# A change to a kernel

A Trainium2 kernel in raw Bass. Each change is traced through the code before it is run; then its result is given, and at the end why.

## The inputs

From the reference program:

~~~python
D_MODEL = 1024
BATCH = 1
SEQ = 256
DEPTH = 2
HEAD_DIM = 64
NSA_HEADS = 6
NSA_KV_GROUPS = 2
NSA_REP = NSA_HEADS // NSA_KV_GROUPS
N_BRANCH = 3
CMP_LEN = 32
CMP_STRIDE = 16
CMP_HIDDEN = 2 * HEAD_DIM
SEL_BLOCK = 64
SEL_TOP_N = 16
WINDOW = 512
NSA_Q_BLOCK = 32
MLA_HEADS = 5
MLA_Q_RANK = 256
MLA_KV_RANK = 128
MLA_NOPE_DIM = 64
MLA_ROPE_DIM = 32
MLA_V_DIM = 64
ATTN_Q_BLOCK = 128
RET_HEADS = 5
RET_CHUNK = 128
ROPE_THETA = 500000.0
PARTIAL_ROPE_DIM = HEAD_DIM // 4
RET_THETA = 10000.0
D_FF = 4 * D_MODEL
NORM_EPS = 1e-6
NEG_INF = -1e30
FORCE_SCORE = 1e9
NSA_Q_W = NSA_HEADS * HEAD_DIM
NSA_KV_W = NSA_KV_GROUPS * HEAD_DIM
NSA_GATE_W = NSA_HEADS * N_BRANCH
MLA_OUT_W = MLA_HEADS * MLA_V_DIM
RET_W = RET_HEADS * HEAD_DIM
MIX_WIDTH = NSA_Q_W + MLA_OUT_W + RET_W
IN_SIZES = (NSA_Q_W, NSA_KV_W, NSA_KV_W, NSA_KV_W, NSA_KV_W, NSA_KV_W, NSA_KV_W, NSA_GATE_W,
            MLA_Q_RANK, MLA_KV_RANK, MLA_ROPE_DIM, RET_W, RET_W, RET_W, RET_W)
CTX_LEN = 256
def setup_inputs(seed=0):
    out = dict(first_inputs(seed))
    for name, value in second_inputs(seed + 1).items():
        if name != "x":
            out[name + "_2"] = value
    return out
def setup_inputs(seed=0):
    import zlib
    import numpy as np
    out = dict(_drawn_inputs(seed))
    spreads = {}
    factors = {'ln1_gain': 2.784,
     'cmp_pos_k': 8.0,
     'mla_q_norm': 8.0,
     'mla_kv_norm': 8.0,
     'ret_gn_gain': 6.633,
     'final_gain': 2.807,
     'ctx_2': 3.464,
     'ab_b_ada_2': 8.0,
     'ab_norm_g_2': 8.0,
     'ab_conv_b_2': 8.0,
     'ab_ln_g_2': 8.0,
     'ab_ln_b_2': 8.0,
     'ab_q_norm_g_2': 8.0,
     'ab_k_norm_g_2': 8.0,
     'cd_b_ada_2': 8.0,
     'cd_norm_g_2': 7.008,
     'cd_rpb_2': 8.0}
    for name, (base, spread) in spreads.items():
        noise = np.random.default_rng([zlib.crc32(name.encode()), seed]).standard_normal(out[name].shape)
        drawn = base * np.exp(spread * noise) if base else spread * noise
        out[name] = __import__('jax').numpy.asarray(drawn.astype(out[name].dtype))
    for name, factor in factors.items():
        out[name] = (out[name] * factor).astype(out[name].dtype)
    return out
~~~

## The kernel

This version passes the check below. Parts that the changes do not touch are left out, as marked.

~~~python
from contextlib import ExitStack, contextmanager
import numpy as np
import concourse.bass as bass
from concourse import mybir
F32 = mybir.dt.float32
F32R = mybir.dt.float32r
I32 = mybir.dt.int32
ALU = mybir.AluOpType
ACT = mybir.ActivationFunctionType
AX = mybir.AxisListType
P = 128
D = 1024
KC = D // P
SEQ = 256
# ... lines 15 to 28 left out
AHEAD = 2
PIECES = 4
PIECE = PART // PIECES
BANK = 512
NSA_H, NSA_G, NSA_R = 6, 2, 3
MLA_H, MLA_NOPE, MLA_PE, MLA_QK = 5, 64, 32, 96
# ... lines 35 to 63 left out
CTX_GLU = "ctx_glu"
# ... lines 65 to 73 left out
        self.engine, self.done, self.n = engine, done, 0
# ... lines 75 to 83 left out
    for key, name, at, n in uses:
        first[key], first_part[key] = len(halves), n_parts
        if key in ADA_AT:
# ... lines 87 to 104 left out
def build_program(nc, dram, out):
    plan, first, first_part = slab_plan()
    with ExitStack() as ctx:
# ... lines 108 to 112 left out
        mixed = sbuf("mixed", [P, 4, D])
        ident = sbuf("ident", [P, P])
        sums = sbuf("sums", [P, 96])
        rstd = sbuf("rstd", [P, 64])
# ... lines 117 to 123 left out
        scales = sbuf("scales", [P, 2, 2, KC])
# ... lines 125 to 132 left out
        banks = ctx.enter_context(nc.psum_tensor("banks", [P, 8, BANK], F32))
# ... lines 134 to 147 left out
        def load_half(sp, i):
# ... lines 149 to 160 left out
            sp.dma_start(ring[:, i % SLOTS, 0:width], dram[name][at, :, c0:c0 + width]).then_inc(
# ... lines 162 to 166 left out
        def load_behind(sp, key, n_slabs, halves=2):
# ... lines 168 to 183 left out
        def split_lo(dve, key, q):
            n = first_part[key] + q
            dve.wait_ge(hi_ready, n + 1)
            nc.vector.tensor_tensor(w_lo[:, n % PARTS, :], part_source(key, q), w_hi[:, n % PARTS, :].bitcast(F32),
                                    ALU.subtract).then_inc(part_ready, 1)
            if q % 2 == 1:
                dve.wait_ge(part_ready, n + 1)
                dve.sem_inc(half_used, 1)
# ... lines 192 to 218 left out
        def split_own(split, engine, key, q):
            if q >= (AHEAD if key in next_key.values() else 0):
                split(engine, key, q)
# ... lines 222 to 234 left out
        def adapt_products(pe, key, j, bank, signal=True):
# ... lines 236 to 248 left out
        def turn_conditions(rows, dst):
            for f in range(4):
                mm = nc.tensor.matmul(dst[:, 4 * f:4 * f + 4], rows[:, f * P:(f + 1) * P], select[:, 0:4],
                                      start=True, stop=True)
            return mm
        def add_biases(kind, s, turned, n=1):
# ... lines 255 to 262 left out
        def keep_busy(bank, n):
            for _ in range(n):
                nc.tensor.matmul(banks[:, bank, 0:P], ident[:], ident[:], start=True, stop=True)
# ... lines 266 to 286 left out
        def norm_programs(signals, hidden, tiles, scales, shifts=None, spare=None, load_rest=None, power=None, zeros=None,
                          behind=None):
            (squares_summed, norm_step, norm_rstd, scaled, scaled_too, x_turned, norm_high, norm_whole,
             norm_low) = signals
            T, per = len(tiles), len(scales)
            width = T * P
            span = width // per
            hi, lo = hidden
# ... lines 295 to 306 stand in the diff
                return groups[group_of[c]][-1] + 1
# ... lines 308 to 310 left out
            def square_on_vector():
# ... lines 312 to 315 left out
            def square_on_scalar():
                for n in others:
# ... lines 318 to 324 stand in the diff
                        nc.vector.scalar_tensor_tensor(out=lo[:, c, 0:width], in0=turned(c), scalar=scales[0][:, c:c + 1],
                                                       in1=hi[:, c, 0:width].bitcast(F32), op0=ALU.mult,
                                                       op1=ALU.subtract).then_inc(norm_low, 1)
                        if early_split is not None and c % 2 == 1:
# ... lines 329 to 350 stand in the diff
                if shifts is not None:
# ... lines 352 to 354 left out
                here = rstd[:, ROW_RSTD:ROW_RSTD + T]
# ... lines 356 to 360 left out
                last.then_inc(norm_rstd, 1)
            def on_scalar(act, early_split=None):
# ... lines 363 to 365 left out
                for c in range(KC):
                    act.wait_ge(x_turned, group_of[c] + 1)
                    for v in range(per):
                        cols = slice(v * span, (v + 1) * span)
                        shift = {} if shifts is None else {"bias": shifts[v][:, c:c + 1]}
                        nc.scalar.activation(hi[:, c, cols], turned(c)[:, cols],
                                             ACT.Copy if shifts is None else ACT.Identity,
                                             scale=scales[v][:, c:c + 1], **shift).then_inc(norm_high, 1)
# ... lines 374 to 377 left out
            def turn(group):
                for c in groups[group]:
                    for n, t in enumerate(tiles):
                        src = mixed if shifts is not None else x
                        mm = nc.tensor.transpose(turned(c)[:, n * P:(n + 1) * P], src[:, t, c * P:(c + 1) * P], ident[:])
                mm.then_inc(x_turned, 1)
            def low_here(pe, n_chunks):
                pe.wait_ge(norm_low, n_chunks)
            def on_tensor(pe):
                if load_rest is not None:
# ... lines 388 to 391 left out
                    for n, t in enumerate(tiles):
                        pe.wait_ge(x_tile_here[t], 16)
                        for c in range(KC):
                            mm = nc.tensor.transpose(turned(c)[:, n * P:(n + 1) * P], x[:, t, c * P:(c + 1) * P], ident[:])
                            if n == T - 1 and c == all_high(c) - 1:
                                mm.then_inc(x_turned, 1)
                    keep_busy(0, 6)
                    return
                for group in range(min(len(groups), 4 + alone // 2)):
                    turn(group)
# ... lines 402 to 415 stand in the diff
                if norm is not None and s == 0:
                    norm["before_pair"](pe, q)
# ... lines 418 to 421 left out
                for kk, t in ([(kk, t) for t in tiles for kk in range(2)] if by_tile else
                              [(kk, t) for kk in range(2) for t in tiles]):
                    k = 2 * q + kk
                    cols = slice(t * P, (t + 1) * P)
                    mm = multiply(banks[:, 4 * (s % 2) + t, 0:width], (hi[:, k, cols], lo[:, k, cols]),
                                  (wh[:, kk, 0:width], wl[:, kk, 0:width]), k == 0, k == KC - 1)
                    if by_tile and kk == 1 and t != tiles[-1]:
                        mm.then_inc(tile_done, 1)
# ... lines 430 to 436 stand in the diff
                if here is not None:
                    here(pe, q)
                pe.wait_ge(part_ready, first_part[key] + 4 * s + q + 1)
# ... lines 440 to 445 stand in the diff
                        right = (hi[:, k, 0:tokens], lo[:, k, 0:tokens])
                        if tokens == BANK:
                            mm = multiply(banks[:, bank0 + f, :], left, right, k == 0, k == KC - 1)
                        else:
                            mm = multiply(banks[:, bank0 + f // 2, (f % 2) * SEQ:(f % 2 + 1) * SEQ], left, right,
                                          k == 0 and f % 2 == 0, k == KC - 1, shares_bank=True)
                mm.then_inc(part_used, 1)
# ... lines 453 to 460 left out
        late_row = rstd_rows
        def copy_out(engine, dst, src, scale=None, bias=None):
# ... lines 463 to 471 left out
        def ctx_rows(signals, c0=2, known=False):
            row_sums, row_rstd = sums[:, c0:c0 + 2], rstd[:, c0:c0 + 2]
            ctx_summed, ctx_step, ctx_rstd, ctx_scaled, ctx_scaled_too = signals
            def on_gpsimd(pool):
                step = InOrder(pool, ctx_step)
                pool.wait_ge(ctx_summed, 2)
                step(nc.gpsimd.tensor_scalar(row_rstd, row_sums, 1.0 / D, EPS, ALU.mult, ALU.add))
                nc.gpsimd.tensor_tensor(row_rstd, row_rstd, minus_half[:, 2:4], ALU.pow).then_inc(ctx_rstd, 1)
# ... lines 480 to 485 stand in the diff
            def scale_on_scalar(act):
# ... lines 487 to 490 left out
            def scale_on_vector(dve):
# ... lines 492 to 495 left out
            def scaled(pe):
# ... lines 497 to 503 stand in the diff
            def chunk(c):
                return banks[:, (2, 3, 6, 7)[c // 2], c % 2 * SEQ:(c % 2 + 1) * SEQ]
            def turn():
                for c in range(KC):
                    for t in (2, 3):
                        mm = nc.tensor.transpose(chunk(c)[:, (t - 2) * P:(t - 1) * P],
                                                 mixed[:, t, c * P:(c + 1) * P], ident[:])
                    if c % 2 == 1:
                        mm.then_inc(ctx_turned, 1)
# ... lines 513 to 516 left out
            def lows(dve):
                for c in range(KC + 1):
# ... lines 519 to 525 left out
                    if c >= 1:
                        dve.wait_ge(ctx_whole, c)
                        nc.vector.tensor_tensor(lo[:, c - 1, at:at + SEQ], spare[:, (c - 1) % 2, :],
                                                hi[:, c - 1, at:at + SEQ].bitcast(F32),
                                                ALU.subtract).then_inc(ctx_low, 1)
# ... lines 531 to 536 left out
        def turned_attention(signals, units, buffers, finish_vector, finish_scalar):
            probs, probsT, nmax, total, inverse = buffers
            n_units = len(units)
            HELD, TURNED = len(probs), len(probsT)
            S, T = 0, 4
            TURN, VALUES, SCALE = 3, 5, 2
            SUMS = 6
            (scores_ready, max_ready, probs_ready, probs_scaled, probs_turned, turned_copied,
             values_ready, dve_step, y_ready, high_ready) = signals
            def tensor_programs(pe):
                def scores(i):
                    if i >= 3:
                        pe.wait_ge(probs_ready, i - 2)
                    pair = range(i, min(i + 2, n_units))
# ... lines 551 to 557 left out
                def turn(i):
                    pe.wait_ge(probs_scaled, i + 1)
                    if i >= 2:
                        pe.wait_ge(turned_copied, i - 1)
                    for c in range(units[i]["width"] // P):
                        mm = nc.tensor.transpose(banks[:, T + i % 2, c * P:(c + 1) * P],
                                                 probs[i % HELD][:, c * P:(c + 1) * P], ident[:])
                    mm.then_inc(probs_turned, 1)
                def values(i):
                    pair = range(i, min(i + 2, n_units))
                    pe.wait_ge(turned_copied, pair[-1] + 1)
# ... lines 569 to 583 left out
                def rest(turn_banks_free, beside):
                    for i in range(TURN, n_units + VALUES):
                        if i % 2 == 1 and i + 1 < n_units:
# ... lines 587 to 594 stand in the diff
                return begin, rest
            def vector_programs(dve):
# ... lines 597 to 646 left out
            def scalar_programs(act):
                def exponential(i):
# ... lines 649 to 654 left out
                    for r, (_, _, c0, n, _, _, _) in enumerate(units[i]["rows"]):
                        last = nc.scalar.activation(probs[i % HELD][:, c0:c0 + n], src[:, c0:c0 + n], ACT.Exp,
                                                    scale=-1.0, bias=nmax[:, i % SUMS, r:r + 1],
                                                    accum_out=total[:, i % SUMS, r:r + 1])
# ... lines 659 to 678 left out
        def project_features(key, hidden, fgT, qT, kT, v_rows, silu_z, fourier_y, tables, spare, tanh_z, load_bias, mask_bias,
                             norm_of, ctx_norm, fourier, attention, n_units):
            F, Q, K, V, Z = 0, 1, 2, 3, 4
# ... lines 682 to 685 left out
            with stage("evacuated", "bias_here", "tables_here", "gates_here", "tanh_ready", "channels_ready",
                       "gate_turned", "gate_biased", "ctx_added", "channels_copied", "tokens_ready", "tokens_copied", "product_ready",
# ... lines 688 to 690 left out
                    gate_turned, gate_biased, ctx_added, channels_copied, tokens_ready, tokens_copied, product_ready,
                    bias_masked, fourier_gated, fourier_high, *signals), nc.Block() as block:
# ... lines 693 to 703 stand in the diff
                    return banks[:, bank, half * SEQ:(half + 1) * SEQ]
                def halves_of(bank):
# ... lines 706 to 746 left out
                def _(pool):
                    right = slice(BANK, 2 * BANK)
                    for t in (2, 3):
                        nc.gpsimd.tensor_tensor(x[:, t, right], mixed[:, t, right], x[:, t, right],
                                                ALU.add).then_inc(ctx_added, 1)
                    norm["gpsimd"](pool)
                    rows["gpsimd"](pool)
# ... lines 754 to 760 stand in the diff
                    pe.wait_ge(evacuated, F + 1)
                    multiply_features(pe, key, K, hidden, BANK, chunks["here"])
# ... lines 763 to 765 left out
                    multiply_features(pe, key, Z, hidden, SEQ)
# ... lines 767 to 788 left out
                    def beside(i):
# ... lines 790 to 795 left out
                        if i in (15, 16):
                            pe.wait_ge(probs_ready, n_units - 3)
                            mix_tokens(i - 13, half_of(0, i - 15))
                        if i == 19:
                            pe.wait_ge(probs_ready, n_units - 1)
# ... lines 801 to 808 left out
                def _(act):
# ... lines 810 to 831 left out
                    for q in range(24):
# ... lines 833 to 839 stand in the diff
                            copy_products(q // 4 - 1)
                        if 5 <= q < 9:
# ... lines 842 to 856 left out
                def _(dve):
                    dve.wait_ge(half_used, first[key])
                    def early(pair):
                        if pair in (0, 2):
                            split_lo(dve, key, pair // 2 + 1)
                    norm["vector"](dve, early)
                    lows = chunks["lows"](dve)
                    masked = mask_bias(dve, bias_here, bias_masked)
# ... lines 865 to 873 stand in the diff
                            dve.wait_ge(gate_turned, 1)
                            add_biases(1, ADA_AT["cd_turn"][1], banks[:, GATE, 0:32], 2).then_inc(gate_biased, 1)
                        if 5 <= q < 9:
                            advance(lows, 4)
# ... lines 878 to 891 left out
        def out_project(key, turned_y, tiles, gates=None, ctx_hidden=None, spare=None, attended=None, own_squares=None):
            beside = ctx_hidden is not None
# ... lines 894 to 898 left out
            with stage("own_added", "own_squared", "own_step", "own_rstd", "gated", "tile_done", "turned_here", "gate_done", "high_ready",
# ... lines 900 to 913 left out
                def _(pe):
# ... lines 915 to 931 left out
                    for s in range(2):
                        multiply_slab(pe, key, s, turned_y, BANK, tiles, norm={"before_pair": here},
                                      behind=turn_ctx if beside and s == 0 else None,
# ... lines 935 to 985 left out
                def _(dve):
# ... lines 987 to 1003 left out
                    def low(g):
                        dve.wait_ge(high_ready, g + 1)
                        nc.vector.tensor_tensor(y_lo[:, 4 + g, :], gated_y[g], y_hi[:, 4 + g, :].bitcast(F32),
                                                ALU.subtract).then_inc(low_ready, 1)
                    if attended is None:
                        for g in range(4):
                            dve.wait_ge(high_ready, g + 1)
                            nc.vector.tensor_tensor(y_lo[:, 2 * g:2 * g + 2, :], rows_turned(g),
                                                    y_hi[:, 2 * g:2 * g + 2, :].bitcast(F32),
                                                    ALU.subtract).then_inc(low_ready, 1)
# ... lines 1014 to 1048 left out
        def attend(units, buffers, aside=None, aside_scalar=None):
            probs, probsT, nmax, total, inverse = buffers
            n_units = len(units)
            S, T, O = 0, 4, 6
            TURN, VALUES, WEIGH = 2, 4, 5
            SUMS = 6
# ... lines 1055 to 1072 left out
                    def turn(i):
                        pe.wait_ge(probs_ready, i + 1)
                        if i >= 2:
                            pe.wait_ge(turned_copied, i - 1)
                        for c in range(units[i]["width"] // P):
                            mm = nc.tensor.transpose(banks[:, T + i % 2, c * P:(c + 1) * P],
                                                     probs[:, i % 3, c * P:(c + 1) * P], ident[:])
                        mm.then_inc(probs_turned, 1)
# ... lines 1081 to 1177 left out
        def attend_by_feature(units, probs, probsT, finals, gate_chunk, aside, aside_scalar, next_key, burst):
# ... lines 1179 to 1181 left out
            S, T = 0, 4
            SCALE, TURN, VALUES = 2, 3, 8
            SUMS = 6
# ... lines 1185 to 1194 left out
            with stage("scores_ready", "max_ready", "probs_ready", "inverted", "scaled_vector", "scaled_pool",
# ... lines 1196 to 1209 left out
                def _(pe):
# ... lines 1211 to 1220 left out
                    def turn(i):
                        wait_scaled(pe, i)
                        if i >= 2:
                            pe.wait_ge(turned_copied, i - 1)
                        for c in range(0, BANK, P):
                            mm = nc.tensor.transpose(banks[:, T + i % 2, c:c + P], probs[i % HELD][:, c:c + P], ident[:])
                        mm.then_inc(probs_turned, 1)
                    def values(i):
# ... lines 1229 to 1231 left out
                        pair = (i, i + 2)
# ... lines 1233 to 1259 left out
                    for i in range(n_units + VALUES + 2):
# ... lines 1261 to 1268 left out
                        if i >= VALUES and i % 4 == 0 and i - VALUES < n_units:
                            values(i - VALUES)
                        if i >= VALUES and i % 4 == 2 and i - VALUES < n_units:
# ... lines 1272 to 1279 stand in the diff
                            adapt_products(pe, key, 0, ROWS[0])
# ... lines 1281 to 1386 left out
        def rope_steps(dve, step, v, cos, sin, half, temps):
            T, H = v.shape[1], v.shape[2]
# ... lines 1389 to 1581 left out
        def project_and_prepare(layer, hidden, widths, proj, four, cosT, sinT, gn_gain, branch, find_angles,
                                angles, norm_of, load_rest, zeros):
            key, n_slabs = ("w_in", layer), len(widths)
            temps = [four[:, i, :] for i in range(4)]
            with stage("evacuated", "dve_step", "pool_step", "sums_ready", "rstd_ready", "tanh_ready", "gain_here",
# ... lines 1587 to 1589 left out
                norm = norm_programs(signals, hidden, *norm_of, load_rest=load_rest, zeros=zeros)
                first_load = load_rest is not None
                def early(split, engine):
                    return (lambda q: split_own(split, engine, key, q)) if first_load else None
# ... lines 1594 to 1611 left out
                def _(act):
                    norm["scalar"](act, early(split_hi, act))
                    def copy_products(s):
                        if s < n_slabs - 1:
                            products_done(act, key, s)
                        act.wait_ge(norm["rstd"], 1)
# ... lines 1618 to 1643 left out
                def _(pool):
                    norm["gpsimd"](pool)
                    step = InOrder(pool, pool_step)
                    pool.wait_ge(sums_ready, 1)
                    step(nc.gpsimd.tensor_scalar(rstd[:, 0:4], sums[:, 0:4], EPS, None, ALU.add))
# ... lines 1649 to 1655 stand in the diff
                        a, b = table
                        view = proj[:, :, c0:c0 + n * d].rearrange("p t (h d) -> p t h d", h=n)
# ... lines 1658 to 1660 left out
                    def preparation():
# ... lines 1662 to 1681 left out
                        for t in range(TT):
                            for c0, n, k in ((CQ0, 256, t), (CKV0, P, TT + t)):
                                nc.vector.tensor_scalar(proj[:, t, c0:c0 + n], proj[:, t, c0:c0 + n], rstd[:, k:k + 1],
                                                        None, ALU.mult)
                                yield
                        yield from rotate(Q0, 12, HD, ROPE_P)
                    more = preparation()
# ... lines 1689 to 1696 stand in the diff
        def adapted(i):
            return ada_rows[:, i * BANK:(i + 1) * BANK]
# ... lines 1699 to 1732 left out
        def small_products(layer, turning, proj, latents, k2, flat, pos_of, kcT, vc, mla_q, mla_k, mla_v, cosT, sinT, four, gn_gain,
# ... lines 1734 to 1745 left out
            with stage("latents_turned", "latents_here", "tokens_turned", "heads_turned", "heads_copied",
# ... lines 1747 to 1757 left out
                def _(pe):
                    def turn(g, bank):
                        for j, src in enumerate(turning[g][0]):
                            mm = nc.tensor.transpose(banks[0:src.shape[-1], bank, j * P:(j + 1) * P], src, ident[:])
                        return mm
                    def turn_heads(g):
                        if g >= 2:
                            pe.wait_ge(heads_copied, g - 1)
                        turn(g, 5 + g % 2).then_inc(heads_turned, 1)
                    for bank, g in enumerate(LATENTS):
                        turn(g, bank).then_inc(latents_turned, 1)
                    turn(TOKENS, 2).then_inc(tokens_turned, 1)
# ... lines 1770 to 1798 left out
                    turn_conditions(adapted(0), banks[:, 7, :]).then_inc(turned, 1)
# ... lines 1800 to 1822 left out
                def _(dve):
# ... lines 1824 to 1855 left out
                    dve.wait_ge(turned, 1)
# ... lines 1857 to 1928 left out
        def compress_and_retain(layer, proj, fT, kcT, vc, cmp_add, cmp_keep, branch, decay, four, groups):
# ... lines 1930 to 1936 left out
            SCORES, TURNED, VALUES = 0, 7, 3
            HEADS = (0, 6, 7)
# ... lines 1939 to 1955 left out
            with stage("cmp_scores", "dve_step", "shifted", "exp_ready", "probs_ready", "probs_turned", "probs_copied",
# ... lines 1957 to 2014 left out
                def _(dve):
# ... lines 2016 to 2024 left out
                    nc.vector.tensor_tensor(s, s, sums[:, 0:N].unsqueeze(2).broadcast_to([P, N, N_CMP]),
                                            ALU.subtract).then_inc(shifted, 1)
# ... lines 2027 to 2060 left out
                    dve.wait_ge(turned, 1)
                    add_biases(0, 3 * layer + 1, banks[:, ADA_TURNED, 0:32], 2)
                @block.scalar
                def _(act):
# ... lines 2065 to 2068 left out
                    for t in range(TT):
                        nc.scalar.activation(sq[:, t, :], retained(t), ACT.Square).then_inc(squared, 1)
# ... lines 2071 to 2082 left out
        def feed_forward(layer, sb2, hidden, norm_of, ctx_hidden):
# ... lines 2084 to 2097 left out
            with stage("relu_ready", "square_ready", "high_ready", "u_ready", "tile_done", "weights_here", "weights_half",
# ... lines 2099 to 2195 left out
                def _(act):
# ... lines 2197 to 2229 left out
                    if beside:
# ... lines 2231 to 2239 left out
                        nc.scalar.activation(u_hi[:, FFN_GROUPS % 2, :, :].rearrange("p f s -> p (f s)"),
                                             mixed[:, 0, :], ACT.Square, scale=D ** -0.5,
                                             accum_out=sums[:, 4:5]).then_inc(gained_squared, 1)
# ... lines 2243 to 2245 left out
                        act.wait_ge(gained, 3)
                        act.wait_ge(two_rstd, 2)
# ... lines 2248 to 2254 stand in the diff
                        dve.wait_ge(high_ready, g + 1)
                        nc.vector.tensor_tensor(u_lo[:, g % 2, :, :], square[:], u_hi[:, g % 2, :, :].bitcast(F32),
                                                ALU.subtract).then_inc(u_ready, 1)
# ... lines 2258 to 2265 left out
                    if beside:
                        dve.wait_ge(weights_here, 16)
# ... lines 2268 to 2275 stand in the diff
                        split_ahead(split_lo, dve, CTX_GLU)
# ... lines 2277 to 2283 stand in the diff
                        if not beside and i == 2:
                            dve.wait_ge(loaded, n_loaded[0])
                            rows["square_vector"]()
                        split_own(split_lo, dve, key, 4 * i + PARTS)
# ... lines 2288 to 2291 left out
                    dve.wait_ge(norm["rstd"], 1)
# ... lines 2293 to 2320 left out
        def project_and_norm(key, turned_y, tiles, gate, gain, squares, last_chunk, last_fourier):
# ... lines 2322 to 2324 left out
            with stage("gain_here", "gated", "added", "tile_done", "squared", "pool_step", "rstd_ready", "gained",
# ... lines 2326 to 2330 left out
                gate_chunk, high_chunk, low_chunk = last_chunk
# ... lines 2332 to 2349 left out
                        multiply_slab(pe, key, s, turned_y, BANK, tiles, norm={"before_pair": here},
                                      tile_done=tile_done if s else None)
                @block.scalar
                def _(act):
# ... lines 2354 to 2359 left out
                    for s in range(2):
                        for t in tiles:
                            act.wait_ge(added, 2 * s + t + 1)
                            nc.scalar.activation(squares[:, 2 * s + t, :], x[:, t, s * BANK:(s + 1) * BANK], ACT.Square, scale=D ** -0.5,
                                                 accum_out=means[:, 2 * s + t:2 * s + t + 1]).then_inc(squared, 1)
# ... lines 2365 to 2380 left out
                def _(dve):
# ... lines 2382 to 2398 left out
                    for q in range(8):
                        split_own(split_lo, dve, key, q)
                        if q == 2:
                            dve.wait_ge(y_high, 1)
                            low_chunk().then_inc(y_low, 1)
# ... lines 2404 to 2418 left out
        def second_block(shared_hidden, free_shared):
            with ExitStack() as local:
# ... lines 2421 to 2529 left out
                with scope("cd") as sb2:
# ... lines 2531 to 2550 left out
                    def mask_bias(dve, bias_here, bias_masked):
                        dve.wait_ge(bias_here, 16 * 2 * TT * D_HEADS)
                        for i in range(0, TT * D_HEADS, 4):
                            here = bias[:, i:i + 4, :].rearrange("p h (r c) -> p (h r) c", c=GRID_W)
                            nc.vector.tensor_tensor(here, col_mask[:].unsqueeze(1).broadcast_to(
                                [P, 4 * ROWS, GRID_W]), here, ALU.subtract).then_inc(bias_masked, 1)
# ... lines 2557 to 2596 left out
                    def low_chunk(k):
                        return nc.vector.tensor_tensor(y_lo[:, 4 + k, :], y_attend[:, k, :],
                                                       y_hi[:, 4 + k, :].bitcast(F32), ALU.subtract)
# ... lines 2600 to 2651 left out
        def project_and_convolve(key, hidden, proj, uT, conv_w, conv_b, head_gains, axial, gained, gain_cols,
# ... lines 2653 to 2658 left out
            Q, KV, N_KV = 2, 3, 2 * B_KV * HD
# ... lines 2660 to 2665 left out
            with stage("evacuated", "tanh_ready", "glu_ready", "zeroed", "tap_done", "weights_here", "weights_half",
# ... lines 2667 to 2673 left out
                    nc.sbuf_tensor("ab_whole", [P, 2, SEQ], F32) as spare, \
                    nc.sbuf_tensor("ab_tanh", [P, 2 * SEQ], F32) as tanh, \
                    nc.sbuf_tensor("ab_squares", [P, HD], F32) as squares, nc.Block() as block:
# ... lines 2677 to 2712 left out
                def multiply_keys_and_gates(pe):
                    hi, lo = hidden
# ... lines 2715 to 2729 left out
                def multiply_last_gates(pe):
                    hi, lo = hidden
# ... lines 2732 to 2760 left out
                    adapt_products(pe, "cd_heads", 1, HEAD_ROWS_BANKS[1])
                    keep_busy(BUSY_BANK, 6)
# ... lines 2763 to 2769 stand in the diff
                    pe.wait_ge(glu_ready, 2)
                    multiply_keys_and_gates(pe)
                    pe.wait_ge(evacuated, 4)
                    multiply_features(pe, key, KV + 1, hidden, BANK)
# ... lines 2774 to 2776 left out
                def _(act):
# ... lines 2778 to 2789 left out
                    for q in range(4 * n_slabs):
# ... lines 2791 to 2813 left out
                        for i in range(max(n0, 0), min(n0 + HEADS_A_PART, 4 * H)):
                            n = squares_in_order[i]
                            c0 = AB_Q0 + n % H * HD
                            nc.scalar.activation(squares[:], proj[:, n // H, c0:c0 + HD], ACT.Square,
                                                 accum_out=sums[:, n:n + 1]).then_inc(sums_ready, 1)
# ... lines 2819 to 2830 left out
                    for half in range(2):
                        c = slice(2 * half, 2 * half + 2)
                        nc.scalar.activation(mixed[:, c, BANK:2 * BANK], conv_y[:, c, :],
                                             ACT.Square).then_inc(squared, 1)
# ... lines 2835 to 2840 left out
                        keep_adapted(act, "cd_heads", j, HEAD_ROWS_BANKS[j], head_rows[:, j, :])
# ... lines 2842 to 2848 stand in the diff
                            out=uT[:, 2 * s:2 * s + 2, CONV_PAD:CONV_PAD + SEQ],
# ... lines 2850 to 2862 left out
                    nc.vector.tensor_scalar(conv_w, conv_w, 0.5, None, ALU.mult).then_inc(weights_half, 1)
# ... lines 2864 to 2870 stand in the diff
                            add_biases(1, 0, banks[:, 3, 0:32], 2)
# ... lines 2872 to 2913 left out
        HEADS = B_HEADS + B_KV
# ... lines 2915 to 2925 left out
        def rotate_own_heads(dve, proj, gained, heads_step, heads_rotated):
            half = HD // 2
            width = HEADS * half
# ... lines 2929 to 2964 left out
    cols = [c for pair in NSA_PAIRS for h in pair for c in range(h * HD, (h + 1) * HD)]
# ... lines 2966 to 2969 left out
    per = MLA_NOPE + HD
# ... lines 2971 to 3005 left out
    cols = list(range(AB_Q0))
# ... lines 3007 to 3064 left out
~~~

## The check

Each version is built for the chip and then run in the instruction-level simulator with its race detector on. The run must end, and the outputs must be finite and agree with the reference within bounds. A version can fail by a data race, a semaphore race, a deadlock, NaN or inf, wrong values, a read of memory that it has not written, or a refusal by the build. The simulator fills memory that was never written with NaN and refuses most reads of bytes that still belong to an earlier tile.

## Change 1, to the kernel above

~~~diff
--- before.py
+++ after.py
@@ -295,12 +295,12 @@
             mine = [n for n in range(T) if n % 2 == 0]
             others = [n for n in range(T) if n % 2 == 1]
             shared = BANK // width
-            alone = 2 if shifts is None and shared == 2 else 0
+            alone = 2 if shared == 2 else 0
             groups = [[c] for c in range(alone)] + [list(range(c, c + shared)) for c in range(alone, KC, shared)]
             group_of = {c: i for i, group in enumerate(groups) for c in group}
             def turned(c):
                 if c < alone:
-                    return banks[:, 2 + c, 0:width]
+                    return banks[:, 2 + c, BANK - width:BANK]
                 c -= alone
                 return banks[:, 4 + c // shared % 4, c % shared * width:(c % shared + 1) * width]
             def all_high(c):
@@ -318,7 +318,7 @@
                     t = tiles[n]
                     nc.scalar.activation(mixed[:, t, :], x[:, t, :], ACT.Square,
                                          accum_out=sums[:, n:n + 1]).then_inc(squares_summed, 1)
-            def on_vector(dve, early_split=None, behind_first=None):
+            def on_vector(dve, early_split=None, behind_first=None, ahead_of_squares=None):
                 if shifts is None:
                     for c in range(KC):
                         dve.wait_ge(norm_high, all_high(c))
@@ -329,22 +329,34 @@
                             early_split(c // 2)
                         if behind_first is not None and c == 1:
                             behind_first()
+                    if ahead_of_squares is not None:
+                        ahead_of_squares()
                     if early_split is None:
                         square_on_vector()
                     return
+                def whole_chunk(c):
+                    if c >= 2:
+                        dve.wait_ge(norm_low, c - 1)
+                    for v in range(per):
+                        cols = slice(v * span, (v + 1) * span)
+                        nc.vector.tensor_scalar(spare[:, c % 2, cols], turned(c)[:, cols], scales[v][:, c:c + 1],
+                                                shifts[v][:, c:c + 1], ALU.mult, ALU.add).then_inc(norm_whole, 1)
+                def low_chunk(c):
+                    dve.wait_ge(norm_whole, per * (c + 1))
+                    nc.vector.tensor_tensor(lo[:, c, 0:width], spare[:, c % 2, :],
+                                            hi[:, c, 0:width].bitcast(F32), ALU.subtract).then_inc(norm_low, 1)
                 for c0 in range(0, KC, 2):
-                    dve.wait_ge(norm_high, per * (c0 // shared + 1) * shared)
-                    for c in (c0, c0 + 1):
-                        if c >= 2:
-                            dve.wait_ge(norm_low, c - 1)
-                        for v in range(per):
-                            cols = slice(v * span, (v + 1) * span)
-                            nc.vector.tensor_scalar(spare[:, c % 2, cols], turned(c)[:, cols], scales[v][:, c:c + 1],
-                                                    shifts[v][:, c:c + 1], ALU.mult, ALU.add).then_inc(norm_whole, 1)
-                    for c in (c0, c0 + 1):
-                        dve.wait_ge(norm_whole, per * (c + 1))
-                        nc.vector.tensor_tensor(lo[:, c, 0:width], spare[:, c % 2, :],
-                                                hi[:, c, 0:width].bitcast(F32), ALU.subtract).then_inc(norm_low, 1)
+                    if c0 < alone:
+                        for c in (c0, c0 + 1):
+                            dve.wait_ge(norm_high, per * (c + 1))
+                            whole_chunk(c)
+                            low_chunk(c)
+                    else:
+                        dve.wait_ge(norm_high, per * (c0 // shared + 1) * shared)
+                        for c in (c0, c0 + 1):
+                            whole_chunk(c)
+                        for c in (c0, c0 + 1):
+                            low_chunk(c)
                     if early_split is not None:
                         early_split(c0 // 2)
             def on_gpsimd(pool):
@@ -402,14 +414,17 @@
                 if behind is not None:
                     behind()
                 elif shifts is not None:
-                    keep_busy(0, 8)
+                    keep_busy(0, 3)
+            def before_chunk(pe, k):
+                low_here(pe, k + 1)
             def before_pair(pe, q):
                 low_here(pe, 2 * q + 2)
                 if shared == 1 and q < 2:
                     turn(4 + 2 * q)
                     turn(5 + 2 * q)
             return {"sync": loads, "vector": on_vector, "gpsimd": on_gpsimd, "scalar": on_scalar,
-                    "square_vector": square_on_vector, "square_scalar": square_on_scalar, "tensor": on_tensor, "before_pair": before_pair, "rstd": norm_rstd}
+                    "square_vector": square_on_vector, "square_scalar": square_on_scalar, "tensor": on_tensor, "before_pair": before_pair,
+                    "before_chunk": before_chunk, "rstd": norm_rstd}
         def multiply_slab(pe, key, s, hidden, width, tiles, norm=None, behind=None, tile_done=None):
             hi, lo = hidden
             for q in range(4):
@@ -430,7 +445,7 @@
                 mm.then_inc(part_used, 1)
                 if behind is not None:
                     behind(q)
-        def multiply_features(pe, key, s, hidden, tokens, here=None, bank0=None):
+        def multiply_features(pe, key, s, hidden, tokens, here=None, bank0=None, chunk_here=None):
             hi, lo = hidden
             bank0 = 4 * (s % 2) if bank0 is None else bank0
             for q in range(4):
@@ -440,6 +455,8 @@
                 wh, wl = part(key, 4 * s + q)
                 for kk in range(2):
                     k = 2 * q + kk
+                    if chunk_here is not None:
+                        chunk_here(pe, k)
                     for f in range(4):
                         cols = slice(f * P, (f + 1) * P)
                         left = (wh[:, kk, cols], wl[:, kk, cols])
@@ -480,6 +497,10 @@
             def square_on_scalar():
                 nc.scalar.activation(mixed[:, 3, :], x[:, 3, :], ACT.Square,
                                      accum_out=row_sums[:, 1:2]).then_inc(ctx_summed, 1)
+            def square_both_on_scalar():
+                nc.scalar.activation(mixed[:, 2, :], x[:, 2, :], ACT.Square,
+                                     accum_out=row_sums[:, 0:1]).then_inc(ctx_summed, 1)
+                square_on_scalar()
             def square_on_vector():
                 nc.vector.tensor_tensor_reduce(mixed[:, 2, :], x[:, 2, :], x[:, 2, :], 1.0, 0.0, ALU.mult,
                                                ALU.add, row_sums[:, 0:1]).then_inc(ctx_summed, 1)
@@ -497,7 +518,7 @@
                 pe.wait_ge(ctx_scaled, 1)
                 pe.wait_ge(ctx_scaled_too, 1)
             return {"gpsimd": on_gpsimd, "square_scalar": square_on_scalar, "square_vector": square_on_vector,
-                    "scale_scalar": scale_on_scalar, "scale_vector": scale_on_vector, "scaled": scaled}
+                    "square_both": square_both_on_scalar, "scale_scalar": scale_on_scalar, "scale_vector": scale_on_vector, "scaled": scaled}
         def ctx_chunks(signals, hidden, at, scale, shift, spare):
             ctx_turned, ctx_high, ctx_whole, ctx_low = signals
             hi, lo = hidden
@@ -587,8 +608,9 @@
                             scores(i + 1)
                         if i == TURN:
                             turn_banks_free()
-                        if i < n_units + TURN:
+                        if i % 2 == 1 and i < n_units + TURN:
                             turn(i - TURN)
+                            turn(i - TURN + 1)
                         beside(i)
                         if i % 2 == 1 and i >= VALUES:
                             values(i - VALUES)
@@ -693,11 +715,13 @@
                 own_signals, signals = signals[0:len(TURNED_SIGNALS)], signals[len(TURNED_SIGNALS):]
                 probs_ready = own_signals[TURNED_SIGNALS.index("probs_ready")]
                 rows, chunks = ctx_rows(signals[0:5]), ctx_chunks(signals[5:9], hidden, SEQ, *ctx_norm, spare)
-                GATE = 3
-                def turn_gates():
+                GATE = 7
+                def turn_first_gates():
                     turn_conditions(turn_row, banks[:, GATE, 0:16])
-                    turn_conditions(late_row, banks[:, GATE, 16:32]).then_inc(gate_turned, 1)
-                norm = norm_programs(signals[9:], hidden, *norm_of, spare=spare, behind=turn_gates)
+                def turn_last_gates(pe, q):
+                    if q == 1:
+                        turn_conditions(late_row, banks[:, GATE, 16:32]).then_inc(gate_turned, 1)
+                norm = norm_programs(signals[9:], hidden, *norm_of, spare=spare, behind=turn_first_gates)
                 def z_banks(s):
                     return banks[:, 4 * (s % 2):4 * (s % 2) + 2, :]
                 def half_of(bank, half):
@@ -754,7 +778,7 @@
                 @block.tensor
                 def _(pe):
                     norm["tensor"](pe)
-                    multiply_features(pe, key, F, hidden, SEQ, norm["before_pair"])
+                    multiply_features(pe, key, F, hidden, SEQ, turn_last_gates, chunk_here=norm["before_chunk"])
                     rows["scaled"](pe)
                     chunks["turn"]()
                     multiply_features(pe, key, Q, hidden, SEQ)
@@ -833,7 +857,7 @@
                         split_own(split_hi, act, key, q)
                         if q == 2:
                             act.wait_ge(ctx_added, 2)
-                            rows["square_scalar"]()
+                            rows["square_both"]()
                         if q == 3:
                             rows["scale_scalar"](act)
                         if q >= 5 and q % 4 == 1:
@@ -865,9 +889,6 @@
                     for q in range(24):
                         if q != AHEAD:
                             split_own(split_lo, dve, key, q)
-                        if q == 2:
-                            dve.wait_ge(ctx_added, 2)
-                            rows["square_vector"]()
                         if q == 3:
                             rows["scale_vector"](dve)
                         if q == 2:
@@ -1272,8 +1293,11 @@
                             values(i - VALUES - 1)
                         if i == TURN + 1:
                             pe.wait_ge(groups_summed, 2)
-                        if TURN <= i < n_units + TURN:
+                        if TURN <= i <= TURN + 1:
                             turn(i - TURN)
+                        if i > TURN + 1 and i % 2 == 1 and i < n_units + TURN:
+                            turn(i - TURN)
+                            turn(i - TURN + 1)
                         if i == TURN:
                             spread_roots()
                         if i == TURN + 2:
@@ -1649,7 +1673,8 @@
                     nc.gpsimd.tensor_tensor(rstd[:, 0:4], rstd[:, 0:4], minus_half[:, 0:4], ALU.pow).then_inc(rstd_ready, 1)
                 @block.vector
                 def _(dve):
-                    norm["vector"](dve, early(split_lo, dve), None if first_load else lambda: split_lo(dve, key, 1))
+                    norm["vector"](dve, early(split_lo, dve), None if first_load else lambda: split_lo(dve, key, 1),
+                                   None if first_load else lambda: split_lo(dve, key, AHEAD))
                     step = InOrder(dve, dve_step)
                     sq = four[:, 0, :]
                     def rotate(c0, n, d, table):
@@ -1689,8 +1714,8 @@
                     angle_steps = find_angles(dve, step, angles_ready) if layer == 0 else iter(())
                     if first_load:
                         norm["square_vector"]()
-                    for q in range(4 if first_load else 0, 4 * n_slabs):
-                        split_own(split_lo, dve, key, q)
+                    for q in range(4 if first_load else AHEAD + 1, 4 * n_slabs):
+                        split_lo(dve, key, q)
                         advance(angle_steps, 0 if q < 6 else 3)
                         advance(more, 0 if q < 11 else 2 if q < 14 else 3)
                     advance(more)
@@ -2248,7 +2273,8 @@
                         nc.scalar.activation(mixed[:, 0, :], mixed[:, 0, :], ACT.Copy, scale=rstd[:, 4:5])
                 @block.vector
                 def _(dve):
-                    norm["vector"](dve, None, lambda: split_lo(dve, CTX_GLU if beside else key, 1))
+                    norm["vector"](dve, None, lambda: split_lo(dve, CTX_GLU if beside else key, 1),
+                                   lambda: split_lo(dve, CTX_GLU if beside else key, AHEAD))
                     def activate(g):
                         dve.wait_ge(relu_ready, g + 1)
                         nc.vector.tensor_tensor(square[:], relu[:], relu[:], ALU.mult).then_inc(square_ready, 1)
@@ -2268,8 +2294,8 @@
                         nc.vector.tensor_scalar(ctx_w, ctx_w, 0.5, None, ALU.mult).then_inc(weights_half, 1)
                         dve.wait_ge(weights_half, 1)
                         taps = convolution_taps(ctx_uT, convolved_ctx, ctx_w, feats2[:, 32:36], tap_done, glu_ready)
-                        for q in range(8):
-                            split_own(split_lo, dve, CTX_GLU, q)
+                        for q in range(AHEAD + 1, 8):
+                            split_lo(dve, CTX_GLU, q)
                             if q == 5:
                                 dve.wait_ge(zeroed, 2)
                                 ctx_gate(0)
@@ -2277,7 +2303,8 @@
                         ctx_gate(1)
                     for i in range(2 * FFN_GROUPS):
                         for q in range(PARTS):
-                            split_own(split_lo, dve, key, 4 * i + q)
+                            if beside or 4 * i + q != AHEAD:
+                                split_own(split_lo, dve, key, 4 * i + q)
                             advance(taps, 2)
                         if i >= 1 and FFN_ORDER[i - 1][0] == "w_up":
                             activate(FFN_ORDER[i - 1][1])
@@ -2763,7 +2790,7 @@
                 @block.tensor
                 def _(pe):
                     norm["tensor"](pe)
-                    multiply_features(pe, key, 0, hidden, SEQ, norm["before_pair"])
+                    multiply_features(pe, key, 0, hidden, SEQ, chunk_here=norm["before_chunk"])
                     multiply_features(pe, key, 1, hidden, SEQ)
                     pe.wait_ge(glu_ready, 1)
                     multiply_slab(pe, key, Q, hidden, BANK, tiles)
@@ -2842,7 +2869,7 @@
                 @block.vector
                 def _(dve):
                     split_lo(dve, key, 0)
-                    norm["vector"](dve, lambda pair: split_lo(dve, key, 1) if pair == 0 else None)
+                    norm["vector"](dve, lambda pair: split_lo(dve, key, pair // 2 + 1) if pair in (0, 2) else None)
                     def gate(s):
                         dve.wait_ge(tanh_ready, s + 1)
                         nc.vector.scalar_tensor_tensor(
@@ -2864,7 +2891,8 @@
                     dve.wait_ge(weights_half, 1)
                     taps = convolution_taps(uT, convolved, conv_w, conv_b, tap_done, glu_ready)
                     for q in range(4 * n_slabs):
-                        split_own(split_lo, dve, key, q)
+                        if q != AHEAD:
+                            split_own(split_lo, dve, key, q)
                         if q == 5:
                             dve.wait_ge(zeroed, 2)
                         if q == 5:
~~~

### Trace

1. Hunks in order.
(a) `norm_programs`: `alone` becomes 2 for every norm with shared == 2. Chunks 0 and 1 move to columns `BANK - width:BANK` of banks 2 and 3.
(b) `on_vector`: new `ahead_of_squares`; in the shifted path, chunks below `alone` are handled one at a time. Semaphores norm_high, norm_whole, norm_low; buffer `spare`.
(c) `keep_busy` goes from 8 to 3; new `before_chunk`.
(d) `multiply_features` gets `chunk_here`.
(e) New `square_both_on_scalar`: mixed[:, 2], sums, ctx_summed.
(f) `turned_attention.rest`: two turns per odd step.
(g) `project_features`: GATE 3 to 7, gates turned in two places, `chunk_here`, both squares on Scalar.
(h) `attend_by_feature`: two turns per odd step above TURN + 1.
(i) `project_and_prepare` and `feed_forward`: the low split of part AHEAD moves ahead of the squares.
(j) `project_and_convolve`: `chunk_here`, part 2 split at pair 2.

2. Group arithmetic in (a), width 256. shared = 2, alone = 2, so groups are [0],[1],[2,3],[4,5],[6,7]: five. `range(min(len(groups), 4 + alone // 2))` = 5, so all are turned up front. Banks: chunk 0 in 2, chunk 1 in 3, both at 256:512; chunks 2,3 in bank 4; 4,5 in 5; 6,7 in 6. Bank 7 is free. Width 512: shared = 1, alone = 0, unchanged.

3. Is `before_chunk`, which never calls `turn`, used with shared == 1? `low_chunk` pairs `lo[:, c, 0:width]` with `spare[:, c % 2, :]`. `ab_whole` is [P, 2, SEQ], bound as `spare`, which gives width 256. For `project_features` the first slab takes SEQ tokens and the context is placed at SEQ, so 256 also. Nothing is left unturned.

4. Collisions between Scalar and Vector on turned banks. c = 0: Vector waits norm_high >= per, when Scalar has finished bank 2 and moved to bank 3. c = 1: waits 2*per; Scalar is then on bank 4. c0 = 2: per*(1+1)*2 = 4*per, Scalar done with bank 4. c0 = 6: 8*per. The PSUM rule in the Trainium skill (two engines in one bank and quadrant collide) is respected. Spare slots: c = 0 and 1 use slots 0 and 1; c = 2 waits norm_low 1; c = 7 waits 6. Each `low_chunk(c)` waits norm_whole per*(c+1). Counts agree.

5. PE with `before_chunk`: chunk k waits norm_low k+1, which names chunks 0..k in Vector order. Parts: low part 1 comes after pair 0, part 2 after pair 2. PE part 0 needs only chunks 0 and 1, so no cycle. The last wait is norm_low 8, after which banks 2, 3 and 6 have no readers; the context transposes into 2, 3, 6, 7 follow it.

6. Bank 3 in `project_and_convolve`: `add_biases(1, 0, banks[:, 3, 0:32], 2)` reads columns 0:32. The norm now writes 256:512 of that bank. If the conditions were turned in an earlier stage, do transposes destroy them? The Trainium skill (PSUM page) states that a `first_mm` clears bits, not data, over the bank; the values stay. The Vector read follows its own norm waits, so PE's transposes are finished. Their writer is in left-out lines, but the chosen columns do not meet them.

7. GATE 7. `turn_first_gates` writes columns 0:16 after the transposes; `turn_last_gates` writes 16:32 at q == 1 and raises gate_turned. Its start flag clears bits of a finished group only. PE completes matmuls in order, so one increment covers both halves. Vector at q == 2 waits gate_turned 1; PE reaches q == 1 after part 0 and chunks 0 and 1, all issued earlier. The slab writes banks 0 and 1. Bank 7 is next written by `chunks["turn"]`, behind `rows["scaled"]`, which needs ctx_scaled_too from Vector at q == 3, after the bias reads. Ordered.

8. `square_both`: Scalar at q == 2 waits ctx_added 2, so Pool's reads of mixed[:, 2:4, right] and writes of x are over. It writes sums columns 2 and 3 and raises ctx_summed twice; Pool waits 2. The removed Vector block took its own ctx_added wait and one increment with it, so the total is still 2. Vector's scale follows the row rstd through Pool, so its touch of mixed tile 3 is behind Scalar's. The sum carries no scale in either form, and `1.0 / D` is applied by Pool.

9. Splits. In `project_and_prepare`: q = 1 at c == 1, q = 2 ahead of the squares, then 3 onwards; each once. With first_load the loop starts at 4, where split_own equals split_lo. In `feed_forward`: beside, CTX_GLU goes 1, 2, then 3..7; not beside, the key skips 4*i+q == 2. `project_and_convolve`: 0, 1, 2, skip 2, then 3. The line `4 * i + PARTS` suggests PARTS = 3, so part 3 stays after them and slots 0..2 hold parts 0..2 relative to the key.

10. Can waiting on hi_ready for part 2 before the squares form a cycle? Scalar would have to wait for norm rstd before its own split of part 2. `copy_products` carries that wait and concerns finished slabs, later than part 2. For `feed_forward` and `project_and_convolve` the Scalar lines are left out. `project_features` already splits low part 2 inside its norm in the passing version.

11. (f), TURN 3. i = 3: turns 0, 1; i = 5: 2, 3; i = 7: 4, 5. For n_units even, the last is i = n+1: n-2, n-1. The units appear as TT times heads, hence even. At i = 7, turn(5) waits probs_scaled 6 and turned_copied 4. `values(2)` in the same step also needs turned_copied 4, and unit 5's scores were issued at i = 3. Copy 3 needs at most the values of unit 1, issued at i = 5. A cycle would need Vector to wait for step-7 values before scaling unit 5; those lines are left out.

12. (h). i = 3: turn 0; i = 4: turn 1; i = 5: 2, 3; i = 9: 6, 7; n even ends at i = n+1. No repeat, no gap. At i = 9, turn(7) waits turned_copied 6, so copy 5 must complete with only values(0), pair (0, 2), issued at i = 8; values(1), pair (1, 3), comes at i = 10. With four turned buffers, copy 5 would need unit 1 and hang; with five or more it would not. The buffer count is left out. At i = 13, turn(11) needs copy 9: with five buffers that is unit 4, issued at i = 12, fine. The preserved single turns at TURN and TURN + 1 keep `groups_summed` and `spread_roots` in their places.

13. Weighing. Printed counts, banks and part indices all close. The open points are the probsT depth in step 12, the Vector waits in step 11 and the Scalar order in step 10, all possible deadlocks on unseen lines. The riskiest new access is the norm's use of banks 2 and 3, closed by `banks[:, 2 + c, BANK - width:BANK]` together with `dve.wait_ge(norm_high, per * (c + 1))`. The forecast is a pass, with deadlock as the main alternative.

Verdict before the run: it passes the check (chance of passing: 76 in 100).

### Result

The version passed the check. It also gave the right result on a Trainium2 chip.

## Why change 1 passed

A near version failed with a data race:

~~~text
PsumBankConflict: PSUM bank conflict (core 0): PE WRITE(banks) and the earlier DVE READ(banks) both use PSUM bank 7, partitions 0-31, and nothing orders them: the earlier instruction is DVE instruction #1281 and engine PE is only synchronized with DVE instructions through #1280.
Prior Instruction I-12031 : DVE TensorTensor wait:S[gate_turned_16]>=1 out=[dt.float32@ada_set+80:[[96, 128], [1, 16]]] in=[dt.float32@banks_set+3584:[[4096, 128], [4, 8], [1, 2]], dt.float32@feats2_set+52:[[68, 128], [1, 8], [0, 2]]] op=AluOpType.add  update:S[gate_biased_16]++1
[cut]
~~~

From that version to this one:

~~~diff
--- before.py
+++ after.py
@@ -892,4 +892,5 @@
                         if q == 3:
                             rows["scale_vector"](dve)
+                        if q == 2:
                             dve.wait_ge(gate_turned, 1)
                             add_biases(1, ADA_AT["cd_turn"][1], banks[:, GATE, 0:32], 2).then_inc(gate_biased, 1)
~~~

The place where it could most easily have broken is PSUM bank 7 in `project_features`. With `GATE = 7`, Vector's `add_biases` reads `banks[:, GATE, 0:32]`, and `chunk(c)` in `ctx_chunks` later has PE transpose into banks 2, 3, 6 and 7. PE starts those transposes after `rows["scaled"](pe)`, whose `pe.wait_ge(ctx_scaled_too, 1)` is, by the order the message reports, its wait on Vector's scaling; the line that raises it is left out. That wait protects the bias read only if the read is issued ahead of the increment.

Here the read stands under `if q == 2:`, one trip before `rows["scale_vector"](dve)` at `q == 3`. The near version lacked this `if q == 2:`, so the read followed the scaling at `q == 3`. Its message names the bank 7 read as DVE instruction #1281 and says PE is synchronized only through #1280; #1280 is likely the scaling. The read offset, 3584 elements, is 7 × 512.

The rule comes from the message and the Trainium skill's PSUM page: two engines on one bank and quadrant need an order. Before this change `GATE` was 3, also a bank of `chunk(c)`, and the same `q == 2` placement protected it.

The trace in hindsight. The forecast was right. Step 7 decided it: it places the bias reads before the increment of `ctx_scaled_too` at `q == 3` and calls bank 7 ordered, which is what the near version broke. The last step ranked banks 2 and 3 of the norm as riskier. Steps 7, 8, 10, 11 and 12 rested partly on left-out lines: the scaling waits, the Scalar order, and the Vector waits and probsT depth. The pass settles the possible hangs of steps 10, 11 and 12, and the chip run also gave the right result.

To carry over. When a PSUM read shares a bank with a later matmul or transpose and is protected only by another instruction's increment, check that the read is issued before that increment, down to the loop trip in which each stands.
